# A change to a kernel

A Trainium2 kernel in raw Bass. Each change is traced through the code before it is run; then its result is given, and at the end why.

## The inputs

From the reference program:

~~~python
D_MODEL = 2048
BATCH = 1
SEQ = 256
DEPTH = 2
CHUNK = 64
Q_BLOCK = 128
ROPE_THETA = 10000.0
EPS = 1e-6
NEG = -1e30
D_MIX = D_MODEL
D_FF = 4 * D_MODEL
A_HEADS = 4
A_DQK = D_MIX // 16
A_DV = 2 * A_DQK
A_WIDTH = A_HEADS * A_DV
B_GROUPS = 4
B_CH = D_MIX // 16
B_WIDTH = B_GROUPS * B_CH
B_BLOCK = 128
C_HEADS = 4
C_DH = D_MIX // 16
C_WIDTH = C_HEADS * C_DH
IDX_HEADS = 8
IDX_DH = D_MIX // 32
TOPK_MAX = 256
IN_SIZES = (
    A_HEADS * 2 * A_DQK,
    A_HEADS * 2 * A_DQK,
    A_HEADS * A_DV,
    B_WIDTH,
    B_WIDTH,
    C_WIDTH,
    C_WIDTH,
    C_WIDTH,
    IDX_HEADS * IDX_DH,
    IDX_DH,
    IDX_HEADS,
)
N_IN = sum(IN_SIZES)
kernel_name = "hybrid_diffattn_gmlp_dsa_trunk"
_drawn_inputs = setup_inputs
def setup_inputs(seed: int = 0) -> dict:
    key = jax.random.key(seed)
    ks = jax.random.split(key, 17)
    def nrm(k, shape, s):
        return jax.random.normal(k, shape, jnp.float32) * s
    L = DEPTH
    return {
        "x": nrm(ks[0], (BATCH, SEQ, D_MODEL), 1.0),
        "c": nrm(ks[1], (BATCH, D_MODEL), 1.0),
        "w_mod": nrm(ks[2], (L, D_MODEL, 6 * D_MODEL), 0.5 * D_MODEL ** -0.5),
        "b_mod": nrm(ks[3], (L, 6 * D_MODEL), 0.01),
        "w_in": nrm(ks[4], (L, D_MODEL, N_IN), D_MODEL ** -0.5),
        "w_out": nrm(ks[5], (L, D_MIX, D_MODEL), D_MIX ** -0.5),
        "a_qnorm": 1.0 + nrm(ks[6], (L, A_DQK), 0.05),
        "a_knorm": 1.0 + nrm(ks[7], (L, A_DQK), 0.05),
        "a_lambda": nrm(ks[8], (L, 4, A_DQK), 0.1),
        "a_subln": 1.0 + nrm(ks[9], (L, A_DV), 0.05),
        "b_vnorm": 1.0 + nrm(ks[10], (L, B_WIDTH), 0.05),
        "b_ws": nrm(ks[11], (L, B_GROUPS, B_BLOCK, B_BLOCK), B_BLOCK ** -0.5),
        "b_bias": 1.0 + nrm(ks[12], (L, B_GROUPS, B_BLOCK), 0.1),
        "c_qnorm": 1.0 + nrm(ks[13], (L, C_DH), 0.05),
        "c_knorm": 1.0 + nrm(ks[14], (L, C_DH), 0.05),
        "w_ff1": nrm(ks[15], (L, D_MODEL, D_FF), D_MODEL ** -0.5),
        "w_ff2": nrm(ks[16], (L, D_FF, D_MODEL), D_FF ** -0.5),
    }
def setup_inputs(seed=0):
    import zlib
    import numpy as np
    out = dict(_drawn_inputs(seed))
    spreads = {}
    factors = {'a_qnorm': 8.0,
     'a_knorm': 8.0,
     'a_subln': 4.952,
     'b_vnorm': 8.0,
     'b_bias': 3.747,
     'c_qnorm': 8.0,
     'c_knorm': 8.0}
    for name, (base, spread) in spreads.items():
        noise = np.random.default_rng([zlib.crc32(name.encode()), seed]).standard_normal(out[name].shape)
        drawn = base * np.exp(spread * noise) if base else spread * noise
        out[name] = __import__('jax').numpy.asarray(drawn.astype(out[name].dtype))
    for name, factor in factors.items():
        out[name] = (out[name] * factor).astype(out[name].dtype)
    return out
~~~

## The kernel

This version passes the check below. Parts that the changes do not touch are left out, as marked.

~~~python
import math
from contextlib import ExitStack
import numpy as np
import concourse.bass as bass
from concourse import mybir
F32 = mybir.dt.float32
F32R = mybir.dt.float32r
I32 = mybir.dt.int32
ACT = mybir.ActivationFunctionType
ALU = mybir.AluOpType
AX = mybir.AxisListType
P = 128
D = 2048
S = 256
T = S // P
KT = D // P
DEPTH = 2
D_FF = 4 * D
# ... lines 19 to 25 left out
N = 512
UNIT_KT = 2
UNITS = KT // UNIT_KT
RAW_SLOTS, SPLIT_SLOTS, MOD_SLOTS = 4, 4, 4
AHEAD = SPLIT_SLOTS - 2
MODW = 1024
HALF_TILES = KT
# ... lines 33 to 42 left out
N_OUT_CHUNKS = D // N
UP = D // N
ROUNDS = D_FF // D
IN_UNITS = N_IN_CHUNKS * UNITS
STRAIGHT_UNITS = IN_UNITS + N_OUT_CHUNKS * UNITS
ROUND_UNITS = 2 * UP * UNITS
LAYER_UNITS = STRAIGHT_UNITS + ROUNDS * ROUND_UNITS
LAYER_CHUNKS = LAYER_UNITS // UNITS
LAYER_ACT_CHUNKS = N_IN_CHUNKS + ROUNDS * UP
LAYER_DVE_CHUNKS = N_OUT_CHUNKS + ROUNDS * UP
KT_C, KT_A0, KT_B, KT_A1 = 12, 0, 8, 4
def _out_units():
    early = [KT_C, KT_C + 2, KT_A0, KT_A0 + 2]
    late = [KT_B, KT_B + 2, KT_A1, KT_A1 + 2]
    units = []
    for part in (early, late):
        for j in (0, 1):
            units += [(j, k, part is early and k == early[0], part is late and k == late[-1]) for k in part]
    for j in (2, 3):
        units += [(j, k, k == early[0], k == late[-1]) for k in early + late]
    return units
# ... lines 64 to 73 stand in the diff
GROUPS = {"C": 46, "A0": 67, "A1": 91}
def _steps():
    pe, act, dve = [], [], []
    pe += [("T_ws", 2)]
    dve += [("ws_mask", 2), ("ws", 4)]
    pe += [("T_ik", 12), ("T_iq", 21), ("idx0", 23), ("idx1", 28), ("idx2", 31)]
# ... lines 80 to 96 left out
            else:
                dve += [(f"c{g}{t}", b + o + 4), (f"n{g}{t}", b + o + 11)]
        pe += [("T_x" + g, b + 18)]
        act += [("hi_" + g, b + 19)]
        dve += [("lo_" + g, b + 20)]
    act += [("ev_bv", 97), ("tanh_bv", 99), ("sq_bv", 100), ("ev_bu", 105), ("tanh_bu", 107), ("hi_B", 111)]
    dve += [("poly_bv", 98), ("gelu_bv", 100), ("rs_bv", 102), ("norm_bv", 104),
            ("poly_bu", 106), ("gelu_bu", 108), ("gate_B", 109), ("lo_B", 112)]
    pe += [("z_B", 106), ("T_xB", 110)]
    pe += [("gb_0", 44), ("gb_1", 45)]
    dve += [("g_0", 46), ("g_1", 47)]
    act, dve = ([(name, at + AHEAD) for name, at in s] for s in (act, dve))
    return [sorted(s, key=lambda x: x[1]) for s in (pe, act, dve)]
PE_SIDE, ACT_SIDE, DVE_SIDE = _steps()
def build_trunk(nc, x, c, w_mod, b_mod, w_in, w_out, a_qnorm, a_knorm, a_lambda, a_subln, b_vnorm,
                b_ws, b_bias, c_qnorm, c_knorm, w_ff1, w_ff2, rope, out):
    ctx = ExitStack()
    def sb(name, shape, dt=F32):
        return ctx.enter_context(nc.sbuf_tensor(name, shape, dt))
# ... lines 116 to 119 left out
    with ctx:
        x_sb = sb("x_sb", [P, T, D])
        act_hi = sb("act_hi", [P, KT, S], F32R)
        act_lo = sb("act_lo", [P, KT, S], F32R)
        mid_hi = sb("mid_hi", [P, KT, S], F32R)
        mid_lo = sb("mid_lo", [P, KT, S], F32R)
# ... lines 126 to 128 left out
        raw_mod = sb("raw_mod", [P, MOD_SLOTS, MODW])
        mod_acc = sb("mod_acc", [P, 2, MODW])
        gate = sb("gate", [P, D])
# ... lines 132 to 140 left out
        ident = sb("ident", [P, P])
        ones = sb("ones", [P, 1])
# ... lines 143 to 154 left out
        b_mod_sb = sb("b_mod_sb", [96, DEPTH, P])
        c_rows = sb("c_rows", [KT, P])
        c_raw = sb("c_raw", [P, KT])
        c_exp = sb("c_exp", [P, KT])
        c_act = sb("c_act", [P, KT])
        mod_col = sb("mod_col", [P, 6, KT])
        scale_col = sb("scale_col", [P, KT])
# ... lines 162 to 176 left out
        aux = [ps(f"aux{i}", [P, T * N]) for i in range(2)]
# ... lines 178 to 180 left out
        mod_used, mod_reduced, mod_ready = sem("mod_used"), sem("mod_reduced"), sem("mod_ready")
# ... lines 182 to 188 left out
        gate_sum, gate2_ready = sem("gate_sum"), sem("gate2_ready")
        hidden_ready, hidden_t = sem("hidden_ready"), sem("hidden_t")
        hidden_hi, hidden_lo = sem("hidden_hi"), sem("hidden_lo")
# ... lines 192 to 198 left out
        def step_value(steps, name):
            return [s for s, _ in steps].index(name) + 1
        def after_pe(eng, l, name):
            eng.wait_ge(pe_step[l], step_value(PE_SIDE, name))
        def after_act(eng, l, name):
            eng.wait_ge(act_step[l], step_value(ACT_SIDE, name))
# ... lines 205 to 215 stand in the diff
        def _(pe):
            held = [None, None]
            taken = [0]
            def take_aux(key, free):
                n = taken[0] % 2
                taken[0] += 1
                if held[n] is not None:
                    pe.wait_ge(*held[n])
                held[n] = free
                aux_of[key] = n
                return aux[n]
# ... lines 227 to 230 left out
            def products(slot, left_hi, left_lo, kt0, first, last, bank, width=N):
                for s in range(UNIT_KT):
                    kt = kt0 + s
                    for t in range(T):
                        acc = main[bank][:, t, 0:width]
                        hi = left_hi[:, kt, t * P:(t + 1) * P]
                        lo = left_lo[:, kt, t * P:(t + 1) * P]
                        begin = first and s == 0
# ... lines 239 to 242 left out
                ins.then_inc(unit_used, 1)
            def transposes(dst, src):
                for t in range(T):
                    blocks = src(t).rearrange("p (b c) -> p b c", c=P)
                    for b in range(blocks.shape[1]):
# ... lines 248 to 257 stand in the diff
                                 start=True, stop=False)
                for j in range(cols):
                    ins = nc.tensor.matmul(dst[:, j:j + 1], mod_acc[:, h, j * P:(j + 1) * P], ones[:],
                                           start=False, stop=(j == cols - 1))
                ins.then_inc(mod_reduced, 1)
            def gate_rows(param, i, dst):
                for j in range(8):
                    col = mod_col[:, param, 8 * i + j:8 * i + j + 1].to_broadcast([P, P])
                    ins = nc.tensor.matmul(dst[:, j * P:(j + 1) * P], col, ident[:], start=True, stop=True)
                return ins
            def side(l, name):
                done = pe_step[l]
                if name == "T_ws":
                    dst = take_aux((l, name), dve_frees(l, "ws"))
                    pe.wait_ge(gains_loaded[l], 16 * 8)
                    after_dve(pe, l, "ws_mask")
                    for g in range(4):
                        nc.tensor.transpose(dst[:, g * P:(g + 1) * P], ws_raw[:, g, :], ident[:])
                    nc.tensor.transpose(dst[:, N:N + 4], bias_raw[:], ident[0:4, 0:4]).then_inc(done, 1)
                elif name == "T_ik":
                    dst = take_aux((l, name), act_frees(l, "tv_ik"))
                    after_dve(pe, l, "rope_ik")
                    transposes(dst, lambda t: stage[:, 1, t * S:t * S + 2 * P]).then_inc(done, 1)
                elif name.startswith("T_x"):
                    g = name[3:]
                    dst = take_aux((l, name), dve_frees(l, "lo_" + g))
                    if g == "B":
                        after_dve(pe, l, "gate_B")
                    elif g == "C":
# ... lines 287 to 291 left out
                elif name.startswith("T_"):
                    chunk = name[2:]
                    dst = take_aux((l, name), act_frees(l, "tv_" + chunk))
                    after_dve(pe, l, "rope_" + chunk)
                    transposes(dst, lambda t: stage[:, 1, t * N:(t + 1) * N]).then_inc(done, 1)
                elif name.startswith("idx"):
                    i = int(name[3])
                    dst = take_aux((l, name), dve_frees(l, f"isc{i}"))
# ... lines 300 to 302 left out
                    for j, h in enumerate(heads):
# ... lines 304 to 307 left out
                elif name.startswith("gb_"):
                    i = int(name[3])
                    dst = take_aux((l, name), dve_frees(l, f"g_{i}"))
                    if i == 0:
                        pe.wait_ge(mod_ready, g1_halves(l))
                    gate_rows(G1, i, dst).then_inc(done, 1)
                elif name == "z_B":
                    dst = take_aux((l, name), dve_frees(l, "gate_B"))
# ... lines 316 to 323 left out
                else:
                    kind, g, t = name[0], name[1:-1], int(name[-1])
                    nk = P * (t + 1)
                    if kind == "s":
                        dst = take_aux((l, name), dve_frees(l, f"m{g}{t}"))
# ... lines 329 to 334 left out
                    elif kind == "p":
                        dst = take_aux((l, name), act_frees(l, f"t{g}{t}"))
# ... lines 337 to 342 left out
                        for h in heads:
                            for k in range(t + 1):
                                ins = nc.tensor.transpose(dst[:, j * P:(j + 1) * P],
                                                          scores[:, h, k * P:(k + 1) * P], ident[:])
                                j += 1
                    else:
                        dst = take_aux((l, name), act_frees(l, f"v{g}{t}"))
# ... lines 350 to 361 left out
            def norm(nn):
                for g in range(4):
                    dst = take_aux(("norm", nn, g), (norm_h, 4 * nn + g + 1))
                    pe.wait_ge(norm_x, 4 * nn + g + 1)
                    transposes(dst, lambda t: stage[:, g % 2, t * N:(t + 1) * N]).then_inc(norm_t, 1)
            def ff_round(l, q, base, k_end):
                r0 = l * ROUNDS * UP + UP * q
                for k in range(2, k_end):
                    n = base + k
                    up = k % ROUND_UNITS < UP * UNITS
                    j = k // UNITS
                    pe.wait_ge(lo_ready, n + 1)
                    if k % UNITS == 0:
                        c2 = j - 2
                        if j % 8 in (0, 1, 6, 7):
                            pe.wait_ge(main_free_dve, l * LAYER_DVE_CHUNKS + N_OUT_CHUNKS + UP * q
                                       + (j - 2 - UP if j >= 6 else j - 2) + 1)
                        else:
                            pe.wait_ge(main_free_act, l * LAYER_ACT_CHUNKS + N_IN_CHUNKS + UP * q + c2 + 1)
                    if not up and k % UNITS in (0, 2, 4, 6) and j == UP:
                        pe.wait_ge(hidden_lo, r0 + (k % UNITS) // 2 + 1)
                    left = (act_hi, act_lo) if up else (mid_hi, mid_lo)
                    products(k % SPLIT_SLOTS, left[0], left[1], UNIT_KT * (k % UNITS), k % UNITS == 0,
# ... lines 385 to 416 stand in the diff
            nc.tensor.transpose(dst[:, 0:KT], c_rows[:], ident[0:KT, 0:KT]).then_inc(c_t, 1)
# ... lines 418 to 424 stand in the diff
                steps = list(PE_SIDE)
                for k in range(STRAIGHT_UNITS):
                    n = l * LAYER_UNITS + k
                    pe.wait_ge(lo_ready, n + 1)
                    if k < IN_UNITS:
                        j, u = divmod(k, UNITS)
                        if u % 2 == 0 and j == 0:
                            pe.wait_ge(norm_split, 4 * 2 * l + u // 2 + 1)
                        left, kt0, first, last = (act_hi, act_lo), UNIT_KT * u, u == 0, u == UNITS - 1
                        width = IN_CHUNKS[IN_NAMES[j]][1]
                        if first:
                            if j >= 2:
                                pe.wait_ge(main_free_act, l * LAYER_ACT_CHUNKS + j - 1)
                            elif l:
                                pe.wait_ge(main_free_dve, l * LAYER_DVE_CHUNKS - 1 + j)
                    else:
                        (j, kt0, first, last), width = OUT_UNITS[k - IN_UNITS], N
                        left = (mid_hi, mid_lo)
                        if first:
# ... lines 444 to 449 left out
                            after_dve(pe, l, "lo_" + group)
                        j += N_IN_CHUNKS
                    products(k % SPLIT_SLOTS, left[0], left[1], kt0, first, last,
                             (l * LAYER_CHUNKS + j) % 2, width)
                    while steps and steps[0][1] <= k:
# ... lines 455 to 465 stand in the diff
                    pe.wait_ge(lo_ready, base + k + 1)
                    if k == 0:
                        pe.wait_ge(norm_split, 4 * (2 * l + 1) + 1)
# ... lines 469 to 485 stand in the diff
                held[aux0] = (mod_ready, round_half(q) + 1) if l == 0 else (hidden_lo, (l + 1) * ROUNDS * UP - 1)
                held[1 - aux0] = (mod_ready, round_half(q) + 2) if l == 0 else (hidden_lo, (l + 1) * ROUNDS * UP)
        @block.scalar
        def _(act):
            links = [0]
# ... lines 491 to 494 left out
            def round_hi(n, n_over_slots, slot, half, width=N):
                act.wait_ge(raw_loaded[slot], 16 * (n_over_slots + 1))
                if not isinstance(n, int) or n >= SPLIT_SLOTS:
# ... lines 498 to 500 left out
            def hi(n):
                k = n % LAYER_UNITS
                width = IN_CHUNKS[IN_NAMES[k // UNITS]][1] if k < IN_UNITS else N
                round_hi(n, n // RAW_SLOTS, n % RAW_SLOTS, n % SPLIT_SLOTS, width)
            def side(l, name):
                done = act_step[l]
                kind, _, what = name.partition("_")
                if step_value(ACT_SIDE, name) > 1:
                    act.wait_ge(done, step_value(ACT_SIDE, name) - 1)
                if kind == "ev":
                    c = IN_NAMES.index(what)
                    bank, width = main[(l * LAYER_CHUNKS + c) % 2], IN_CHUNKS[what][1]
                    act.wait_ge(unit_used, l * LAYER_UNITS + UNITS * (c + 1))
# ... lines 514 to 534 left out
                elif kind == "tv":
                    after_pe(act, l, "T_" + what)
                    src = aux[aux_of[l, "T_" + what]][:]
                    if what == "ik":
                        dst, src = idx_keys[:], src[:, 0:2 * S]
                    elif what in ("ck", "ak0", "ak1"):
# ... lines 541 to 547 left out
                    nc.scalar.activation(dst.rearrange("p a b -> p (a b)"), src, ACT.Copy).then_inc(done, 1)
                elif kind == "tanh":
# ... lines 550 to 552 left out
                elif kind == "sq":
                    after_dve(act, l, "gelu_bv")
                    nc.scalar.activation(stage[:, 1, :], stage[:, 2, :], ACT.Square).then_inc(done, 1)
                elif kind == "hi":
                    g = what
                    after_pe(act, l, "T_x" + g)
                    kt = {"C": KT_C, "A0": KT_A0, "B": KT_B, "A1": KT_A1}[g]
                    nc.scalar.activation(mid_hi[:, kt:kt + 4, :].rearrange("p a b -> p (a b)"),
                                         aux[aux_of[l, "T_x" + g]][:], ACT.Copy).then_inc(done, 1)
                else:
# ... lines 563 to 571 left out
                    elif kind == "t":
# ... lines 573 to 575 left out
                        elif g != "C":
                            after_pe(act, l, {"A0": "oC1", "A1": "oA01"}[g])
                        n = (4 if g == "C" else 2) * (t + 1)
                        nc.scalar.activation(probs_t[:, 0:n, :].rearrange("p a b -> p (a b)"),
                                             aux[aux_of[l, f"p{g}{t}"]][:, 0:n * P],
                                             ACT.Copy).then_inc(done, 1)
                    else:
                        after_pe(act, l, f"o{g}{t}")
                        src = aux[aux_of[l, f"o{g}{t}"]]
                        if t == 0 and g != "C":
                            after_pe(act, l, {"A0": "T_xC", "A1": "T_xA0"}[g])
                        if g == "C":
                            after_dve(act, l, f"i{g}{t}")
                            for h in range(4):
                                ins = nc.scalar.activation(
                                    stage[:, 3, t * N + h * DH:t * N + (h + 1) * DH],
                                    src[:, h * DH:(h + 1) * DH], ACT.Copy, scale=row_inv[:, t, h:h + 1])
                        else:
                            if not (g == "A0" and t == 0):
                                after_dve(act, l, "nA00" if g == "A0" else ("nA01" if t == 0 else "nA10"))
                            nc.scalar.activation(stage[:, 3, t * N:(t + 1) * N], src[:, 0:N], ACT.Copy)
                            for h in range(2):
                                ins = nc.scalar.activation(square[:, h * 2 * DH:(h + 1) * 2 * DH],
                                                           src[:, h * 2 * DH:(h + 1) * 2 * DH], ACT.Square,
                                                           accum_out=head_ss[:, h:h + 1])
                        ins.then_inc(done, 1)
            def norm(nn, x_count):
                l, second = divmod(nn, 2)
# ... lines 604 to 613 left out
                shift = SH2 if second else SH1
# ... lines 615 to 622 left out
                def modulate(g):
# ... lines 624 to 626 left out
                    src = aux[aux_of["norm", nn, g]]
                    for j in range(4):
                        kt = 4 * g + j
# ... lines 630 to 642 left out
            def ff_round(l, q, base, k_end):
                r0 = l * ROUNDS * UP + UP * q
                for k in range(2 + AHEAD, k_end):
                    round_hi(base + k, (l * LAYER_UNITS + STRAIGHT_UNITS) // RAW_SLOTS
                             + (ROUND_UNITS // RAW_SLOTS) * q + k // RAW_SLOTS,
                             k % RAW_SLOTS, k % SPLIT_SLOTS)
                    j, u = divmod(k, UNITS)
                    if u == 1 + AHEAD and 1 <= j <= UP:
                        i = j - 1
                        bank = main[(l * LAYER_CHUNKS + N_IN_CHUNKS + N_OUT_CHUNKS + i) % 2]
                        act.wait_ge(unit_used, base + UNITS * j)
                        nc.scalar.activation(stage[:, 0, :], bank[:].rearrange("p t n -> p (t n)"),
                                             ACT.Relu).then_inc(main_free_act, 1)
                        act.wait_ge(main_free_act,
                                    l * LAYER_ACT_CHUNKS + N_IN_CHUNKS + UP * q + i + 1)
                        nc.scalar.activation(stage[:, 0, :], stage[:, 0, :],
                                             ACT.Square).then_inc(hidden_ready, 1)
                    if u == 3 + AHEAD and 1 <= j <= UP:
                        i = j - 1
                        act.wait_ge(hidden_t, r0 + i + 1)
                        nc.scalar.activation(mid_hi[:, 4 * i:4 * i + 4, :].rearrange("p a b -> p (a b)"),
                                             aux[(aux_of["rounds", l] + i) % 2][:],
                                             ACT.Copy).then_inc(hidden_hi, 1)
# ... lines 666 to 677 left out
            for l in range(DEPTH):
                first = l * LAYER_UNITS
# ... lines 680 to 689 left out
                base = first + STRAIGHT_UNITS
# ... lines 691 to 695 left out
        def _(dve):
# ... lines 697 to 710 left out
            def mod_tile(half, h, kt, over_slots):
# ... lines 712 to 715 left out
                if kt == 0:
                    if not isinstance(half, int) or half >= 2:
                        dve.wait_ge(mod_reduced, half - 1)
                    V.tensor_scalar(acc, tile, c_act[:, 0:1], None, ALU.mult).then_inc(mod_used, 1)
                else:
                    dve.wait_ge(mod_used, m)
                    V.scalar_tensor_tensor(out=acc, in0=tile, scalar=c_act[:, kt:kt + 1], in1=acc,
                                           op0=ALU.mult, op1=ALU.add).then_inc(mod_used, 1)
            def mod_columns(half, param, h, src):
                dve.wait_ge(mod_reduced, half + 1)
                at = param * KT + h * (MODW // P)
                cols = mod_col[:].rearrange("p a b -> p (a b)")
                V.tensor_copy(cols[:, bass.ds(at, MODW // P)], src[:, 0:MODW // P]).then_inc(mod_ready, 1)
            def rsqrt(out, ss, inv_n, n):
# ... lines 730 to 734 left out
                for i in range(3):
                    link(V.tensor_tensor(w, g, g, ALU.mult))
                    link(V.scalar_tensor_tensor(out=w, in0=w, scalar=-0.5, in1=v, op0=ALU.mult, op1=ALU.mult))
                    last = V.scalar_tensor_tensor(out=out if i == 2 else g, in0=w, scalar=1.5, in1=g,
# ... lines 739 to 748 left out
            def side(l, name):
                done = dve_step[l]
                kind, _, what = name.partition("_")
# ... lines 752 to 758 left out
                elif name == "ws":
                    after_pe(dve, l, "T_ws")
                    src = aux[aux_of[l, "T_ws"]]
                    V.tensor_copy(ws_t[:].rearrange("p a b -> p (a b)"), src[:, 0:N])
                    V.tensor_copy(bias_t[:], src[:, N:N + 4]).then_inc(done, 1)
# ... lines 764 to 816 left out
                elif kind[:3] == "isc":
# ... lines 818 to 822 left out
                    src = aux[aux_of[l, f"idx{i}"]][:].rearrange("p (h k) -> p h k", h=nh)
# ... lines 824 to 832 left out
                elif kind[:4] == "topk":
# ... lines 834 to 837 left out
                    src = mask[:, t, 0:nk]
                    for r in range(TOPK // 8):
                        dst = scores[:, 2 * t + r % 2, 0:nk]
                        link(V.max(top8[:], src))
                        rep = V.match_replace(dst, top8[:], src, TAKEN)
                        if r < TOPK // 8 - 1:
                            link(rep)
                        src = dst
                    rep.then_inc(done, 1)
                elif name == "mask":
# ... lines 848 to 858 left out
                elif name == "maskA":
# ... lines 860 to 862 left out
                elif kind == "g":
                    i = int(what)
                    after_pe(dve, l, f"gb_{i}")
                    V.tensor_copy(gate[:, i * 1024:(i + 1) * 1024],
                                  aux[aux_of[l, f"gb_{i}"]][:]).then_inc(done, 1)
                elif kind == "poly":
# ... lines 869 to 871 left out
                elif kind == "gelu":
# ... lines 873 to 876 left out
                elif name == "rs_bv":
# ... lines 878 to 884 left out
                elif name == "norm_bv":
# ... lines 886 to 890 left out
                elif name == "gate_B":
                    after_pe(dve, l, "z_B")
                    dve.wait_ge(done, step_value(DVE_SIDE, "gelu_bu"))
                    z = aux[aux_of[l, "z_B"]][:].rearrange("p (t g c) -> p t g c", t=T, g=4)
# ... lines 895 to 899 left out
                elif kind == "lo":
                    g = what
                    after_act(dve, l, "hi_" + g)
                    kt = {"C": KT_C, "A0": KT_A0, "B": KT_B, "A1": KT_A1}[g]
                    V.tensor_tensor(mid_lo[:, kt:kt + 4, :].rearrange("p a b -> p (a b)"),
                                    aux[aux_of[l, "T_x" + g]][:],
                                    mid_hi[:, kt:kt + 4, :].bitcast(F32).rearrange("p a b -> p (a b)"),
                                    ALU.subtract).then_inc(done, 1)
                else:
                    kind, g, t = name[0], name[1:-1], int(name[-1])
                    nk = P * (t + 1)
                    if kind == "m":
# ... lines 912 to 914 left out
                        elif g != "C":
                            after_pe(dve, l, {"A0": "pC1", "A1": "pA01"}[g])
                        src = aux[aux_of[l, f"s{g}{t}"]][:, 0:4 * nk].rearrange("p (m k) -> p m k", m=4)
                        link(V.scalar_tensor_tensor(out=scores[:, :, 0:nk], in0=src, scalar=QK_SCALE,
# ... lines 919 to 922 left out
                    elif kind == "i":
                        after_act(dve, l, f"e{g}{t}")
                        V.reciprocal(row_inv[:, t, :], row_sum[:, t, :]).then_inc(done, 1)
                    elif kind == "c":
# ... lines 927 to 947 left out
            def norm(nn):
                l, second = divmod(nn, 2)
                V.tensor_scalar(scale_col[:], mod_col[:, SC2 if second else SC1, :], 1.0, None, ALU.add)
# ... lines 951 to 960 left out
            def gate_chunk(bank, j, used, before):
                dve.wait_ge(unit_used, used)
                if before is not None:
                    dve.wait_ge(x_ready, before)
                V.tensor_tensor(stage[:, 2, :].rearrange("p (t n) -> p t n", t=T), main[bank][:],
                                gate[:, j * N:(j + 1) * N].unsqueeze(1).broadcast_to([P, T, N]),
                                ALU.mult).then_inc(main_free_dve, 1)
            def add_chunk(j, count):
                cols = slice(j * N, (j + 1) * N)
                dve.wait_ge(main_free_dve, count)
                V.tensor_tensor(x_sb[:, :, cols], x_sb[:, :, cols],
                                stage[:, 2, :].rearrange("p (t n) -> p t n", t=T), ALU.add).then_inc(x_ready, 1)
            def ff_round(l, q, base, k_end):
                r0 = l * ROUNDS * UP + UP * q
# ... lines 975 to 983 stand in the diff
                        dve.wait_ge(hidden_hi, r0 + i + 1)
                        V.tensor_tensor(mid_lo[:, 4 * i:4 * i + 4, :].rearrange("p a b -> p (a b)"),
# ... lines 986 to 1006 stand in the diff
                gate_chunk((l * LAYER_CHUNKS + N_IN_CHUNKS + N_OUT_CHUNKS + j) % 2, j - UP,
                           base + UNITS * (j + 1), down_count(l, q, j))
            def add_down(l, q, j):
                add_chunk(j - UP, down_count(l, q, j) + 1)
            dve.wait_ge(lam_loaded, 16)
# ... lines 1012 to 1016 left out
            link(V.tensor_copy(c_raw[:], aux[aux_of["c"]][:, 0:KT]))
# ... lines 1018 to 1027 left out
            for half in range(HALVES_BEFORE[0]):
                for kt in range(HALF_TILES):
                    mod_tile(half, half % 2, kt, (HALF_TILES * half + kt) // MOD_SLOTS)
                if half:
                    mod_columns(half - 1, (half - 1) // 2, (half - 1) % 2, aux[aux_of["mod", half - 1]])
            half = HALVES_BEFORE[0] - 1
            mod_columns(half, half // 2, half % 2, aux[aux_of["mod", half]])
            for l in range(DEPTH):
                first = l * LAYER_UNITS
                for k in range(2 + AHEAD):
                    straight_lo(first + k)
                dve.wait_ge(mod_ready, HALVES_BEFORE[l])
                norm(2 * l)
                split(2 * l)
                plan = mod_halves(l)
                steps = list(DVE_SIDE)
                finished = {IN_UNITS + i + 2 + AHEAD: OUT_UNITS[i][0] for i in range(N_OUT_CHUNKS * UNITS)
                            if OUT_UNITS[i][3]}
                for k in range(2 + AHEAD, STRAIGHT_UNITS + 2 + AHEAD):
                    straight_lo(first + k)
                    if k in plan:
                        half, p, h, kt = plan[k]
                        mod_tile(half, h, kt, (HALF_TILES * half + kt) // MOD_SLOTS)
                    if k - 3 - AHEAD in plan and plan[k - 3 - AHEAD][3] == HALF_TILES - 1:
                        half, p, h, _ = plan[k - 3 - AHEAD]
                        mod_columns(half, p, h, aux[aux_of["mod", half]])
                    if k in finished:
                        j = finished[k]
                        count = l * LAYER_DVE_CHUNKS + j
                        gate_chunk((l * LAYER_CHUNKS + N_IN_CHUNKS + j) % 2, j, first + k - 1 - AHEAD,
                                   count or None)
                        add_chunk(j, count + 1)
# ... lines 1060 to 1077 stand in the diff
        @block.gpsimd
        def _(pool):
            nc.gpsimd.memset(ident[:], 0.0).then_inc(ident_ready, 1)
            nc.gpsimd.memset(ones[:], 1.0).then_inc(zeroed, 1)
            pool.wait_ge(ident_ready, 1)
            nc.gpsimd.affine_select(out=ident[:], in_=ident[:], compare_op=ALU.not_equal, fill=1.0, base=0,
                                    pattern=[[-1, P]], channel_multiplier=1).then_inc(ident_ready, 1)
        @block.sync
        def _(sp):
            def load_unit(n, slot, src):
                if not isinstance(n, int) or n >= RAW_SLOTS:
                    sp.wait_ge(lo_ready, n - RAW_SLOTS + 1)
                width = src.shape[-1]
                sp.dma_start(raw_w[:, slot, :, 0:width],
                             src.rearrange("(s p) n -> p s n", p=P)).then_inc(raw_loaded[slot], 16)
            def load_mod(l, half, param, h, kt):
                m, slot = HALF_TILES * half + kt, kt % MOD_SLOTS
                if not isinstance(m, int) or m >= MOD_SLOTS:
                    sp.wait_ge(mod_used, m - MOD_SLOTS + 1)
                sp.dma_start(raw_mod[:, slot, :], w_mod[l, kt * P:(kt + 1) * P, bass.ds(param * D + h * MODW, MODW)]
                             ).then_inc(mod_loaded[slot], 16)
            sp.dma_start(c_rows[:], c[0, :].rearrange("(a b) -> a b", b=P)).then_inc(c_loaded, 16)
            sp.dma_start(stage[:, 1, 0:DEPTH * 4 * DH],
                         a_lambda.rearrange("l m d -> (l m d)").partition_broadcast(P)).then_inc(lam_loaded, 16)
            sp.dma_start(b_mod_sb[:], b_mod.rearrange("l (r c) -> r l c", c=P)).then_inc(const_loaded, 16)
            sp.dma_start(rope_sb[:], rope.rearrange("(t p) n -> p t n", p=P)).then_inc(const_loaded, 16)
            for t in range(T):
                sp.dma_start(x_sb[:, t, :], x[0, t * P:(t + 1) * P, :]).then_inc(x_loaded, 16)
            for half in range(HALVES_BEFORE[0]):
                for kt in range(HALF_TILES):
                    load_mod(0, half, half // 2, half % 2, kt)
            for l in range(DEPTH):
                if l:
                    after_pe(sp, l - 1, PE_SIDE[-1][0])
                    after_act(sp, l - 1, ACT_SIDE[-1][0])
                    after_dve(sp, l - 1, DVE_SIDE[-1][0])
                loaded = gains_loaded[l]
                for i, gain in enumerate((a_qnorm, a_knorm, c_qnorm, c_knorm)):
                    sp.dma_start(qk_gain[:, i, :], gain[l, :].partition_broadcast(P)).then_inc(loaded, 16)
                sp.dma_start(sub_gain[:], a_subln[l, :].partition_broadcast(P)).then_inc(loaded, 16)
                sp.dma_start(v_gain[:], b_vnorm[l, :].partition_broadcast(P)).then_inc(loaded, 16)
                sp.dma_start(ws_raw[:], b_ws[l].rearrange("g i j -> i g j")).then_inc(loaded, 16)
                sp.dma_start(bias_raw[:], b_bias[l]).then_inc(loaded, 16)
                plan = mod_halves(l)
                for k in range(STRAIGHT_UNITS):
                    n = l * LAYER_UNITS + k
                    if k < IN_UNITS:
                        j, u = divmod(k, UNITS)
                        col, width = IN_CHUNKS[IN_NAMES[j]]
                        src = w_in[l, UNIT_KT * P * u:UNIT_KT * P * (u + 1), col:col + width]
                    else:
                        j, kt0, _, _ = OUT_UNITS[k - IN_UNITS]
                        src = w_out[l, kt0 * P:(kt0 + UNIT_KT) * P, j * N:(j + 1) * N]
                    load_unit(n, n % RAW_SLOTS, src)
# ... lines 1132 to 1138 stand in the diff
                            src = w_ff1[l, UNIT_KT * P * u:UNIT_KT * P * (u + 1), bass.ds(q * D + j * N, N)]
                        else:
# ... lines 1141 to 1149 stand in the diff
                    sp.dma_start(out[0, t * P:(t + 1) * P, j * N:(j + 1) * N],
                                 x_sb[:, t, j * N:(j + 1) * N]).then_inc(stored, 16)
            sp.wait_ge(stored, 16 * T * (D // N))
_INS = ["x", "c", "w_mod", "b_mod", "w_in", "w_out", "a_qnorm", "a_knorm", "a_lambda", "a_subln", "b_vnorm",
        "b_ws", "b_bias", "c_qnorm", "c_knorm", "w_ff1", "w_ff2"]
# ... lines 1155 to 1174 left out
~~~

## The check

Each version is built for the chip and then run in the instruction-level simulator with its race detector on. The run must end, and the outputs must be finite and agree with the reference within bounds. A version can fail by a data race, a semaphore race, a deadlock, NaN or inf, wrong values, a read of memory that it has not written, or a refusal by the build. The simulator fills memory that was never written with NaN and refuses most reads of bytes that still belong to an earlier tile.

## Change 1, to the kernel above

~~~diff
--- before.py
+++ after.py
@@ -64,10 +64,13 @@
 OUT_UNITS = _out_units()
 SH1, SC1, G1, SH2, SC2, G2 = range(6)
 def mod_plan(l):
-    params = [G1, SH2, SC2, G2] if l == 0 else [SC2, G2]
-    return [(p, h, UNITS + (2 * i + h) * HALF_TILES) for i, p in enumerate(params) for h in (0, 1)]
-ROUND_PARAMS = [SH1, SC1, G1, SH2]
-HALVES_BEFORE = [4, 4 + len(mod_plan(0)) + 2 * ROUNDS]
+    params = [G1, SH2, SC2] if l == 0 else [SC2, G2]
+    tiles = 2 * len(params) * HALF_TILES
+    units = [UNITS + (i * (STRAIGHT_UNITS - UNITS - 2)) // tiles for i in range(tiles)]
+    return [(p, h, units[(2 * i + h) * HALF_TILES:(2 * i + h + 1) * HALF_TILES])
+            for i, p in enumerate(params) for h in (0, 1)]
+ROUND0_HALF = 4 + len(mod_plan(0))
+HALVES_BEFORE = [4, ROUND0_HALF + 4 + 2 * (ROUNDS - 1)]
 ROPED = ["ck", "cq", "ak0", "aq0", "ak1", "aq1"]
 def evac_at(name):
     return IN_NAMES.index(name) * UNITS + UNITS + 1
@@ -205,11 +208,20 @@
         def after_dve(eng, l, name):
             eng.wait_ge(dve_step[l], step_value(DVE_SIDE, name))
         def mod_halves(l):
-            return {u0 + i: (HALVES_BEFORE[l] + n, p, h, i)
-                    for n, (p, h, u0) in enumerate(mod_plan(l)) for i in range(HALF_TILES)}
-        def round_tile_at(i):
-            return 2 + AHEAD + (i * 15) // 8
-        ROUND_TILES = {round_tile_at(i): i for i in range(2 * HALF_TILES)}
+            return {units[i]: (HALVES_BEFORE[l] + n, p, h, i)
+                    for n, (p, h, units) in enumerate(mod_plan(l)) for i in range(HALF_TILES)}
+        def round_half(q):
+            return ROUND0_HALF if isinstance(q, int) and q == 0 else ROUND0_HALF + 2 + 2 * q
+        def round_tiles(l, q, k):
+            if l > 0:
+                return []
+            first = isinstance(q, int) and q == 0
+            n, units = (4 * HALF_TILES, ROUND_UNITS - 6) if first else (2 * HALF_TILES, ROUND_UNITS - 4)
+            found = [i for i in range(n) if 2 + AHEAD + (i * units) // n == k]
+            halves = [(i // HALF_TILES, i % HALF_TILES) for i in found]
+            if first:
+                return [(h // 2, round_half(q) + h, (G2, SH1)[h // 2], h % 2, i) for h, i in halves]
+            return [(1, round_half(q) + h, q, h, i) for h, i in halves]
         aux_of = {}
         block = ctx.enter_context(nc.Block())
         @block.tensor
@@ -248,10 +260,10 @@
                         at = b * S + t * P
                         ins = nc.tensor.transpose(dst[:, at:at + P], blocks[:, b, :], ident[:])
                 return ins
-            def mod_reduce(half, param, h, done):
-                l = 0 if half < HALVES_BEFORE[0] + len(mod_plan(0)) else 1
-                dst = take_aux(("mod", half), (mod_ready, half + 1))
-                pe.wait_ge(mod_used, done)
+            def mod_reduce(half, param, h, l):
+                reduce_into(take_aux(("mod", half), (mod_ready, half + 1)), half, param, h, l)
+            def reduce_into(dst, half, param, h, l):
+                pe.wait_ge(mod_used, HALF_TILES * (half + 1))
                 cols = MODW // P
                 nc.tensor.matmul(dst[:, 0:cols], b_mod_sb[:, l, :],
                                  ident[0:96, bass.ds(param * KT + h * cols, cols)],
@@ -385,32 +397,44 @@
                              k % UNITS == UNITS - 1, (l * LAYER_CHUNKS + N_IN_CHUNKS + N_OUT_CHUNKS + j) % 2)
                     if k % UNITS == 1 and 1 <= j <= UP:
                         i = j - 1
-                        if l == 0:
+                        if l == 0 and isinstance(q, int) and q == 0:
+                            free = {0: None, 1: None, 2: (mod_ready, round_half(q) + 1), 3: (hidden_lo, r0 + 2)}[i]
+                        elif l == 0:
                             free = (mod_ready, round_half(q) - 1 + i) if i < 2 else (hidden_lo, r0 + i - 1)
                         else:
                             free = (hidden_lo, r0 + i - 1)
-                        pe.wait_ge(*free)
+                        if free is not None:
+                            pe.wait_ge(*free)
                         pe.wait_ge(hidden_ready, r0 + i + 1)
                         transposes(aux[(aux0 + i) % 2],
                                    lambda t: stage[:, 0, t * N:(t + 1) * N]).then_inc(hidden_t, 1)
-                    if l == 0 and k == 34:
-                        round_reduce(q, 0, r0)
-                    if l == 0 and k == 62:
-                        round_reduce(q, 1, r0)
-            def round_half(q):
-                return HALVES_BEFORE[0] + len(mod_plan(0)) + 2 * q
-            def round_reduce(q, h, r0):
-                pe.wait_ge(hidden_lo, r0 + 3 + h)
-                pe.wait_ge(mod_used, HALF_TILES * (round_half(q) + h + 1))
-                dst, cols = aux[(aux0 + h) % 2], MODW // P
-                nc.tensor.matmul(dst[:, 0:cols], b_mod_sb[:, 1, :],
-                                 ident[0:96, bass.ds(q * KT + h * cols, cols)], start=True, stop=False)
-                for j in range(cols):
-                    ins = nc.tensor.matmul(dst[:, j:j + 1], mod_acc[:, h, j * P:(j + 1) * P], ones[:],
-                                           start=False, stop=(j == cols - 1))
-                ins.then_inc(mod_reduced, 1)
+                    if l == 0 and isinstance(q, int) and q == 0:
+                        first_round_step(k, r0)
+                    elif l == 0 and k in (34, 62):
+                        h = 0 if k == 34 else 1
+                        pe.wait_ge(hidden_lo, r0 + 3 + h)
+                        reduce_into(aux[(aux0 + h) % 2], round_half(q) + h, q, h, 1)
+            def first_round_step(k, r0):
+                half, a, b = round_half(0), aux[aux0], aux[1 - aux0]
+                if k == 20:
+                    pe.wait_ge(hidden_lo, r0 + 1)
+                    reduce_into(a, half, G2, 0, 0)
+                if k == 34:
+                    pe.wait_ge(hidden_lo, r0 + 3)
+                    reduce_into(a, half + 1, G2, 1, 0)
+                if k == 39:
+                    pe.wait_ge(mod_ready, half + 2)
+                    gate_rows(G2, 0, a).then_inc(gate_sum, 1)
+                    pe.wait_ge(hidden_lo, r0 + 4)
+                    gate_rows(G2, 1, b).then_inc(gate_sum, 1)
+                if k == 50:
+                    pe.wait_ge(gate2_ready, 1)
+                    reduce_into(a, half + 2, SH1, 0, 1)
+                if k == 62:
+                    pe.wait_ge(gate2_ready, 2)
+                    reduce_into(b, half + 3, SH1, 1, 1)
             def g1_halves(l):
-                return HALVES_BEFORE[0] + 2 if l == 0 else HALVES_BEFORE[0] + len(mod_plan(0)) + 6
+                return HALVES_BEFORE[0] + 2 if l == 0 else round_half(G1) + 2
             pe.wait_ge(ident_ready, 2)
             pe.wait_ge(c_loaded, 16)
             dst = take_aux("c", (c_ready, 1))
@@ -418,7 +442,7 @@
             pe.wait_ge(const_loaded, 32)
             pe.wait_ge(zeroed, 1)
             for half in range(HALVES_BEFORE[0]):
-                mod_reduce(half, half // 2, half % 2, HALF_TILES * (half + 1))
+                mod_reduce(half, half // 2, half % 2, 0)
             for l in range(DEPTH):
                 norm(2 * l)
                 plan = mod_halves(l)
@@ -455,11 +479,8 @@
                         side(l, steps.pop(0)[0])
                     if k - 1 in plan and plan[k - 1][3] == HALF_TILES - 1:
                         half, p, h, _ = plan[k - 1]
-                        mod_reduce(half, p, h, HALF_TILES * (half + 1))
+                        mod_reduce(half, p, h, l)
                 assert not steps
-                if STRAIGHT_UNITS - 1 in plan:
-                    half, p, h, _ = plan[STRAIGHT_UNITS - 1]
-                    mod_reduce(half, p, h, HALF_TILES * (half + 1))
                 norm(2 * l + 1)
                 base = l * LAYER_UNITS + STRAIGHT_UNITS
                 for k in (0, 1):
@@ -469,17 +490,20 @@
                         pe.wait_ge(main_free_dve, l * LAYER_DVE_CHUNKS + N_OUT_CHUNKS - 1)
                     products(k, act_hi, act_lo, UNIT_KT * k, k == 0, False,
                              (l * LAYER_CHUNKS + N_IN_CHUNKS + N_OUT_CHUNKS) % 2)
-                for i in (0, 1):
-                    dst = take_aux(("gb2", l, i), (gate2_ready, 2 * l + i + 1))
-                    if i == 0:
-                        pe.wait_ge(mod_ready, HALVES_BEFORE[l] + len(mod_plan(l)))
-                    gate_rows(G2, i, dst).then_inc(gate_sum, 1)
+                if l:
+                    for i in (0, 1):
+                        dst = take_aux(("gb2", l, i), (gate2_ready, 2 * l + i + 1))
+                        if i == 0:
+                            pe.wait_ge(mod_ready, HALVES_BEFORE[l] + len(mod_plan(l)))
+                        gate_rows(G2, i, dst).then_inc(gate_sum, 1)
                 pe.wait_ge(norm_split, 4 * (2 * l + 2))
                 for n in (0, 1):
                     pe.wait_ge(*held[n])
                 aux0 = taken[0] % 2
                 aux_of["rounds", l] = aux0
-                with pe.Fori(0, ROUNDS - 1) as q:
+                if l == 0:
+                    ff_round(l, 0, base, ROUND_UNITS + 2)
+                with pe.Fori(0 if l else 1, ROUNDS - 1) as q:
                     ff_round(l, q, base + ROUND_UNITS * q, ROUND_UNITS + 2)
                 q = ROUNDS - 1
                 ff_round(l, q, base + ROUND_UNITS * q, ROUND_UNITS)
@@ -975,9 +999,7 @@
                 for k in range(2 + AHEAD, k_end):
                     lo(base + k, k % RAW_SLOTS, k % SPLIT_SLOTS)
                     j, u = divmod(k, UNITS)
-                    if l == 0 and k in ROUND_TILES:
-                        h, kt = divmod(ROUND_TILES[k], HALF_TILES)
-                        half = round_half(q) + h
+                    for _, half, _, h, kt in round_tiles(l, q, k):
                         mod_tile(half, h, kt, (HALF_TILES // MOD_SLOTS) * half + kt // MOD_SLOTS)
                     if u == 4 + AHEAD and 1 <= j <= UP:
                         i = j - 1
@@ -986,21 +1008,36 @@
                                         aux[(aux_of["rounds", l] + i) % 2][:],
                                         mid_hi[:, 4 * i:4 * i + 4, :].bitcast(F32).rearrange("p a b -> p (a b)"),
                                         ALU.subtract).then_inc(hidden_lo, 1)
-                    if l == 0 and k in (36 + AHEAD, 64 + AHEAD - 1):
-                        round_columns(l, q, 0 if k == 36 + AHEAD else 1)
+                    if l == 0 and isinstance(q, int) and q == 0:
+                        first_round_step(k)
+                    elif l == 0 and k in (36 + AHEAD, 64 + AHEAD - 1):
+                        h = 0 if k == 36 + AHEAD else 1
+                        mod_columns(round_half(q) + h, q, h, aux[(aux_of["rounds", l] + h) % 2])
                     if u == 1 + AHEAD and j > UP:
                         gate_down(l, q, base, j - 1)
                     if j > UP and u == (2 + AHEAD if j < 2 * UP else 1 + AHEAD):
                         add_down(l, q, j - 1)
                 if k_end == ROUND_UNITS:
                     if l == 0:
-                        round_columns(l, q, 1)
+                        mod_columns(round_half(q) + 1, q, 1, aux[(aux_of["rounds", l] + 1) % 2])
                     gate_down(l, q, base, 2 * UP - 1)
                     add_down(l, q, 2 * UP - 1)
-            def round_half(q):
-                return HALVES_BEFORE[0] + len(mod_plan(0)) + 2 * q
-            def round_columns(l, q, h):
-                mod_columns(round_half(q) + h, q, h, aux[(aux_of["rounds", l] + h) % 2])
+            def first_round_step(k):
+                half = round_half(0)
+                a, b = aux[aux_of["rounds", 0]], aux[1 - aux_of["rounds", 0]]
+                if k == 23:
+                    mod_columns(half, G2, 0, a)
+                if k == 37:
+                    mod_columns(half + 1, G2, 1, a)
+                if k in (41, 42):
+                    gate2_rows(0, k - 41, a if k == 41 else b)
+                if k == 53:
+                    mod_columns(half + 2, SH1, 0, a)
+                if k == 65:
+                    mod_columns(half + 3, SH1, 1, b)
+            def gate2_rows(l, i, src):
+                dve.wait_ge(gate_sum, 2 * l + i + 1)
+                V.tensor_copy(gate[:, i * 1024:(i + 1) * 1024], src[:]).then_inc(gate2_ready, 1)
             def down_count(l, q, j):
                 return l * LAYER_DVE_CHUNKS + N_OUT_CHUNKS + UP * q + j - UP
             def gate_down(l, q, base, j):
@@ -1060,18 +1097,16 @@
                     while steps and steps[0][1] <= k:
                         side(l, steps.pop(0)[0])
                 assert not steps
-                if STRAIGHT_UNITS - 1 in plan:
-                    half, p, h, _ = plan[STRAIGHT_UNITS - 1]
-                    mod_columns(half, p, h, aux[aux_of["mod", half]])
                 dve.wait_ge(mod_ready, HALVES_BEFORE[l] + len(mod_plan(l)))
                 norm(2 * l + 1)
                 split(2 * l + 1)
-                for i in (0, 1):
-                    dve.wait_ge(gate_sum, 2 * l + i + 1)
-                    V.tensor_copy(gate[:, i * 1024:(i + 1) * 1024],
-                                  aux[aux_of["gb2", l, i]][:]).then_inc(gate2_ready, 1)
+                if l:
+                    for i in (0, 1):
+                        gate2_rows(l, i, aux[aux_of["gb2", l, i]])
                 base = first + STRAIGHT_UNITS
-                with dve.Fori(0, ROUNDS - 1) as q:
+                if l == 0:
+                    ff_round(l, 0, base, ROUND_UNITS + 2 + AHEAD)
+                with dve.Fori(0 if l else 1, ROUNDS - 1) as q:
                     ff_round(l, q, base + ROUND_UNITS * q, ROUND_UNITS + 2 + AHEAD)
                 q = ROUNDS - 1
                 ff_round(l, q, base + ROUND_UNITS * q, ROUND_UNITS)
@@ -1132,7 +1167,7 @@
                     if k in plan:
                         load_mod(l, *plan[k])
                 base = l * LAYER_UNITS + STRAIGHT_UNITS
-                with sp.Fori(0, ROUNDS) as q:
+                def ff_round(q):
                     for k in range(ROUND_UNITS):
                         j, u = divmod(k, UNITS)
                         if j < UP:
@@ -1141,9 +1176,12 @@
                             src = w_ff2[l, bass.ds(q * D + UNIT_KT * P * u, UNIT_KT * P),
                                         (j - UP) * N:(j - UP + 1) * N]
                         load_unit(base + ROUND_UNITS * q + k, k % RAW_SLOTS, src)
-                        if l == 0 and k in ROUND_TILES:
-                            h, kt = divmod(ROUND_TILES[k], HALF_TILES)
-                            load_mod(1, HALVES_BEFORE[0] + len(mod_plan(0)) + 2 * q + h, q, h, kt)
+                        for tile in round_tiles(l, q, k):
+                            load_mod(*tile)
+                if l == 0:
+                    ff_round(0)
+                with sp.Fori(0 if l else 1, ROUNDS) as q:
+                    ff_round(q)
             for j in range(D // N):
                 sp.wait_ge(x_ready, DEPTH * LAYER_DVE_CHUNKS - UP + j + 1)
                 for t in range(T):
~~~

### Trace

1. Hunks in order.
- `mod_plan`: drops G2 from layer 0, spreads the tiles over units, adds `ROUND0_HALF`, changes `HALVES_BEFORE`.
- `mod_halves`, `round_half`, `round_tiles`: which unit loads and accumulates which `w_mod` tile (`raw_mod`, `mod_acc`, `mod_used`).
- PE `mod_reduce`/`reduce_into`: `l` passed in, the `mod_used` count derived from `half`.
- PE `ff_round` and `first_round_step`: a special round 0 with G2 and SH1 reductions and G2 gate rows in the two aux PSUM tiles; `g1_halves`.
- PE start and straight loop: call signatures, removal of the tail reduce.
- PE round entry: `gb2` only for layer 1, round 0 peeled, `Fori` from 1.
- DVE `ff_round`, `first_round_step`, `gate2_rows`: the matching evacuations.
- DVE tail: tail columns removed, gate copy conditional, round 0 peeled.
- SP: `ff_round(q)` as a function, round 0 peeled, loads from `round_tiles`.

2. Constants. `evac_at` is index*8+9, and `("ev_bu", 105)` gives index 12, the last input chunk, so there are 13 chunks; IN_UNITS = 104 and STRAIGHT_UNITS = 104 + 32 = 136. HALF_TILES = 16, AHEAD = 2, UP = 4, ROUND_UNITS = 64.

3. Half numbering. Layer 0: 3 params give 6 halves, 4 to 9. ROUND0_HALF = 10, so round 0 owns 10 to 13. `round_half(1)` = 14, `round_half(3)` = 18, the last half being 19. `HALVES_BEFORE[1]` = 10 + 4 + 6 = 20. Every half from 0 to 23 occurs once and in order; the numbering holds.

4. Is the removed tail still needed? Layer 0 has 96 tiles; tile 95 sits at 8 + 95*126//96 = 8 + 124 = 132. The PE reduces at k = 133, and the DVE runs columns at k = 132 + 3 + 2 = 137, inside its range up to 137. Layer 1: tile 63 sits at 8 + 63*126//64 = 132 as well. Nothing lands on unit 135, so the removed tail had no work left. The step between tiles exceeds one unit, so no two tiles collide in the `mod_halves` dictionary.

5. Does spreading the tiles break a consumer in the straight phase? G1 of layer 0 is halves 4 and 5. Half 4 is tiles 0 to 15, the last at 8 + 15*126//96 = 8 + 19 = 27. Half 5 is tiles 16 to 31, the last at 8 + 31*126//96 = 8 + 40 = 48 (3906/96 = 40.7). The PE loop reduces a half when `k - 1 in plan and plan[k - 1][3] == HALF_TILES - 1`, so half 5 is reduced at PE k = 49.

6. The consumer: `pe += [("gb_0", 44), ("gb_1", 45)]`, which no hunk touches; AHEAD is added to `act` and `dve` only. In `side`, `gb_0` runs `pe.wait_ge(mod_ready, g1_halves(l))`, and for layer 0 `g1_halves` returns `HALVES_BEFORE[0] + 2` = 6. The side steps drain at `while steps and steps[0][1] <= k`, so `gb_0` is issued no later than k = 44, unless an earlier listed step holds the list, and the list is sorted by unit.

7. Who raises `mod_ready` to 6? `mod_columns` is the visible incrementer, one per half, and its first line is `dve.wait_ge(mod_reduced, half + 1)`. The count is per half, confirmed by `dve.wait_ge(mod_ready, HALVES_BEFORE[l])` after four columns and by `take_aux(("mod", half), (mod_ready, half + 1))`. Value 6 therefore needs half 5's columns, which need `mod_reduced` >= 6, which is the sixth reduce on the PE.

8. The PE stream is then: units 0 to 44, side `gb_0` waiting for `mod_ready` >= 6, and only at k = 49 the reduce that leads to that value. An engine's instruction stream runs in program order through its own sequencer, and waits block it; the Trainium skill's big-picture page states that each engine has its own stream and that engines meet only through semaphores. Nothing later on the PE can run past the wait. Could another engine supply the increment? The DVE's half 5 columns sit at k = 48 + 3 + 2 = 53 and wait on the PE besides; the DVE's own `g_0` at 46 + 2 = 48 also waits on `gb_0`.

9. Was this ordering sound before? With the old plan half 5 ended at unit 8 + 31 = 39, was reduced at PE k = 40 and evacuated at DVE k = 42, before the PE's unit 44. The old margin came from one tile per unit, and the 126/96 stretch consumes it. So the cycle is new, and it occurs in layer 0 on every schedule. Layer 1 waits for `round_half(2) + 2` = 18, produced in round 2 of layer 0, so it would not block there.

10. Remaining places: round 0. n = 64, units = 58. Tile 15 is at 4 + 13 = 17, tile 31 at 4 + 28 = 32, tile 47 at 4 + 42 = 46, tile 63 at 4 + 57 = 61. The PE reduces at 20, 34, 50 and 62, each after its tiles, with waits `HALF_TILES * (half + 1)` = 176, 192, 208 and 224. Two consecutive tiles in one unit cannot occur more than twice, and `round_tiles` returns a list, so none is dropped.

11. Aux order in round 0. Tile a: transposes i = 0 at k = 9, reduce at 20 after `hidden_lo` r0+1, i = 2 at k = 25 after `mod_ready` half+1 (DVE k = 23), reduce at 34 after `hidden_lo` r0+3, gate rows at 39 after `mod_ready` half+2 (DVE k = 37), reduce at 50 after `gate2_ready` 1, columns at DVE 53. Tile b: i = 1 at k = 17, i = 3 at 33 after r0+2, gate rows at 39 after r0+4 (DVE k = 38), reduce at 62 after `gate2_ready` 2. Every overwrite follows an evacuation wait. `gate` is written at DVE 41 and 42, before `gate_down` at 43.

12. Round 1 entry: i = 0 waits `round_half(1) - 1` = 13, half 12's columns; i = 1 waits 14, half 13's columns at DVE k = 65. These counts agree with step 3. `mod_acc` reuse is guarded by `dve.wait_ge(mod_reduced, half - 1)`.

13. Build aspects: `reduce_into` and `gate_rows` write at most 1024 columns of an aux tile, and `gate2_rows` is a VectorE read of PSUM into SBUF, which the PSUM page allows. `round_half` is now defined before its users in all engines. No refusal shows in the printed lines.

14. Weighing. The first fault met is in step 8: in layer 0, at PE unit 44, `gb_0` waits for a value that only the PE's own later reduce at unit 49 can bring about. It depends on no timing. Later round code closes but would not be reached. The forecast is a deadlock in the straight phase of layer 0.

Verdict before the run: it deadlocks (chance of passing: 3 in 100).

### Result

The version deadlocked.

~~~text
DeadlockException: Deadlock detected!
simulate(): machine quiescent with 43 timeline(s) still parked — deadlock:
  core 0 I-12811: parked on SemWait { wait: SyncWait { sync_type: semaphore, id: 116, ant_name: Some("pe_step0"), wait_mode: sem_ge_imm, wait_value: Some(9), wait_reg: None }, receive_overhead_ns: 7 }
  core 0 I-16872: parked on SemWait { wait: SyncWait { sync_type: semaphore, id: 105, ant_name: Some("lo_ready"), wait_mode: sem_ge_imm, wait_value: Some(50), wait_reg: None }, receive_overhead_ns: 0 }
  core 0 I-19197: parked on SemWait { wait: SyncWait { sync_type: semaphore, id: 96, ant_name: Some("barrier_Pool_Activation_PE_DVE_SP_gather"), wait_mode: sem_ge_imm, wait_value: Some(4), wait_reg: None }, receive_overhead_ns: 8 }
  core 0 I-812: parked on SemWait { wait: SyncWait { sync_type: semaphore, id: 113, ant_name: Some("mod_ready"), wait_mode: sem_ge_imm, wait_value: Some(6), wait_reg: None }, receive_overhead_ns: 29 }
[cut]
~~~

## Trying a fix

Step 8 found this fault: the message's wait for `mod_ready` at 6 is its `gb_0` wait, and the message is cut after it. Both gate steps need PE units past the reduce at 49, with `g_0` and `g_1` following; units 87 and 88 avoid the printed steps nearby.

~~~diff
--- before.py
+++ after.py
@@ -107,6 +107,6 @@
             ("poly_bu", 106), ("gelu_bu", 108), ("gate_B", 109), ("lo_B", 112)]
     pe += [("z_B", 106), ("T_xB", 110)]
-    pe += [("gb_0", 44), ("gb_1", 45)]
-    dve += [("g_0", 46), ("g_1", 47)]
+    pe += [("gb_0", 87), ("gb_1", 88)]
+    dve += [("g_0", 89), ("g_1", 90)]
     act, dve = ([(name, at + AHEAD) for name, at in s] for s in (act, dve))
     return [sorted(s, key=lambda x: x[1]) for s in (pe, act, dve)]
~~~

Half 5 is reduced at PE unit 49 and its columns run at DVE unit 53, well before `gb_0` at 87. The copies run at DVE units 91 and 92, before the first `gate_chunk` at 119. Moving both steps together keeps the aux parity of the steps between. Left-out steps near 87, and the new reduces at 49, 70 and 91 inside the attention groups, could still form another cycle; round 0 is also untried. A pass is likelier than not. Chance of passing: 82 in 100.

The patched version passed the check.

The pass confirms that the wait and its reduce no longer form a cycle, and that rounds and layer 1 run to the end; the patched version was not run on a chip. It cures the fault. The gate rows lose their early place: the copies come at DVE units 91 and 92, still before `gate_chunk` at 119. Units 65 and 66, between `T_xC` and group A0, look open too, but were not run.

## Why change 1 failed

The rule is the code's own program order, with the big-picture page's one stream per engine: a wait can be met only by work that does not stand behind it in that stream. Before the change, tile 31 at unit 39 put the reduce at PE k = 40, ahead of the gate rows. Nothing else kept that order. No timing can satisfy the wait, so a chip would hang too (not run).

The trace in hindsight. The forecast was right. Steps 5 to 8 decided it.

Step 4 is false in "inside its range up to 137": the DVE loop ends at 139. Step 9 is false in "evacuated at DVE k = 42": the unchanged `k - 3 - AHEAD` gives 39 + 5 = 44. Step 10 is false in "cannot occur more than twice": 64 tiles over 58 units leave six units with two tiles.

None of these touches the finding. Step 2's 13 chunks are inferred past left-out lines; the old plan's end at 8 + 128 = 136 agrees. The deadlock kept the first run from the round 0 code of steps 10 to 12; the patched version ran it and passed.

To carry over. When a change moves producer work to later loop steps, by spreading it or otherwise, recompute the step of each fixed-position wait on that work in the same engine's stream: the wait must come after the instruction on that engine which its value needs.
